# A change to a kernel

A Trainium2 kernel in Tile. Each change is traced through the code before it is run; then its result is given, and at the end why.

## The inputs

From the reference program:

~~~python
D_MODEL = 1024
BATCH = 1
SEQ = 512
DEPTH = 1
GRID_W = 64
CTX_LEN = 256
HEAD_DIM = 64
ATTN_HEADS = 8
ATTN_KV_HEADS = 2
GQA_GROUP = ATTN_HEADS // ATTN_KV_HEADS
RET_HEADS = 8
ATTN_WIDTH = ATTN_HEADS * HEAD_DIM
KV_WIDTH = ATTN_KV_HEADS * HEAD_DIM
RET_WIDTH = RET_HEADS * HEAD_DIM
MIX_WIDTH = ATTN_WIDTH + RET_WIDTH
IN_PROJ_WIDTH = ATTN_WIDTH + 2 * KV_WIDTH + 4 * RET_WIDTH
SPLITS = (ATTN_WIDTH, ATTN_WIDTH + KV_WIDTH, ATTN_WIDTH + 2 * KV_WIDTH,
          ATTN_WIDTH + 2 * KV_WIDTH + RET_WIDTH, ATTN_WIDTH + 2 * KV_WIDTH + 2 * RET_WIDTH,
          ATTN_WIDTH + 2 * KV_WIDTH + 3 * RET_WIDTH)
FFN_HIDDEN = -(-8 * D_MODEL // (3 * 256)) * 256
N_MOD = 6
QBLOCK = 128
RET_CHUNK = 128
ROPE_BASE = 10000.0
ATTN_SCALE = HEAD_DIM ** -0.5
EPS = 1e-6
N_MIXERS = 2
N_HY_LAYERS = (DEPTH + N_MIXERS - 1) // N_MIXERS
N_ML_LAYERS = DEPTH // N_MIXERS
SHORT_W = 3
HY_EMB_BANDS = 16
HY_EMB_DIM = 1 + 2 * HY_EMB_BANDS
HY_FILTER_WIDTH = 64
ML_HEADS = 4
def setup_inputs(seed=0):
    out = dict(first_inputs(seed))
    for name, value in second_inputs(seed + 1).items():
        if name != "x":
            out[name + "_2"] = value
    return out
def setup_inputs(seed=0):
    import zlib
    import numpy as np
    out = dict(_drawn_inputs(seed))
    spreads = {}
    factors = {'g_post_mix': 3.685,
     'g_pre_ffn': 2.929,
     'g_post_ffn': 3.753,
     'q_norm_g': 8.0,
     'k_norm_g': 8.0,
     'mod_b_2': 3.708,
     'norm_g_2': 8.0,
     'final_g_2': 19.845,
     'hy_b_in_2': 8.0,
     'hy_sc_b_2': 8.0,
     'hy_f_b1_2': 8.0,
     'hy_f_b2_2': 8.0,
     'hy_f_b3_2': 7.363,
     'hy_freq_2': 8.0,
     'hy_b_out_2': 200.0,
     'ffn_conv_b_2': 58.98}
    for name, (base, spread) in spreads.items():
        noise = np.random.default_rng([zlib.crc32(name.encode()), seed]).standard_normal(out[name].shape)
        drawn = base * np.exp(spread * noise) if base else spread * noise
        out[name] = jnp.asarray(drawn.astype(out[name].dtype))
    for name, factor in factors.items():
        out[name] = (out[name] * factor).astype(out[name].dtype)
    return out
~~~

## The kernel

This version passes the check below. Parts that the changes do not touch are left out, as marked.

~~~python
import math
from contextlib import ExitStack
import numpy as np
import concourse.bass as bass
from concourse import mybir
from concourse.masks import make_identity
F32 = mybir.dt.float32
F32R = mybir.dt.float32r
AF = mybir.ActivationFunctionType
ALU = mybir.AluOpType
AX = mybir.AxisListType
PSUM = bass.MemoryType.PSUM
DRAM = bass.MemoryType.DRAM
D = 1024
N = 512
NCTX = 256
KD = 8
FH = 2816
EPS = 1e-6
C1 = 6.28125
C2 = 2.0 * math.pi - C1
MAGIC = 12582912.0
PI_LO = 3.1415925
NT4 = 28
NFR = 5
FOFF = 0
FA = lambda i: 2 if i < 35 else 0
NEND = 6*17-12-70+2
NT2 = 12
PARTS1 = ((0, 6), (6, 11))
PARTS2 = ((0, 6), (6, 11))
def build(ctx, tc, d):
    nc = tc.nc
    V, A, G, PE = nc.vector, nc.scalar, nc.gpsimd, nc.tensor
    uid = [0]
    def nm(s):
        uid[0] += 1
        return f"{s}_{uid[0]}"
    const = ctx.enter_context(tc.tile_pool(name="const", bufs=1))
    tmp = ctx.enter_context(tc.tile_pool(name="tmp", bufs=2))
    dram = ctx.enter_context(tc.tile_pool(name="dram", bufs=1, space=DRAM))
    psp = ctx.enter_context(tc.tile_pool(name="psp", bufs=2, space=PSUM))
    def t4(shape, dt=F32):
        return tmp.tile(shape, dt, tag="t4", name=nm("t4"), bufs=NT4)
    def t2(shape, dt=F32):
        return tmp.tile(shape, dt, tag="t2", name=nm("t2"), bufs=NT2)
    def sm(shape, dt=F32):
        return tmp.tile(shape, dt, tag="sm", name=nm("sm"), bufs=12)
    def pa2():
        return psp.tile([128, 2, 512], F32, tag="pa", name=nm("pa"), bufs=2)
    def pb():
        return psp.tile([128, 512], F32, tag="pb", name=nm("pb"), bufs=3)
    def pg():
        return psp.tile([128, 512], F32, tag="pg", name=nm("pg"), bufs=1)
    def f(ap):
        return ap.bitcast(F32)
    def split(hi, lo, src):
        A.activation(hi, src, AF.Copy)
        V.tensor_tensor(lo, src, f(hi), op=ALU.subtract)
    def wload(view, shape, own=True):
        raw = tmp.tile(shape, F32, tag="raw", name=nm("raw"), bufs=4)
        nc.sync.dma_start(out=raw, in_=view)
        if own:
            hi = tmp.tile(shape, F32R, tag="hi", name=nm("hi"), bufs=4)
            lo = tmp.tile(shape, F32R, tag="lo", name=nm("lo"), bufs=4)
        else:
            hi, lo = t4(shape, F32R), t4(shape, F32R)
        split(hi, lo, raw)
        return hi, lo
    def mm3(ps, pairs, start=True, stop=True):
        ops = ([(a, c) for a, b, c, e in pairs] + [(a, e) for a, b, c, e in pairs]
               + [(b, c) for a, b, c, e in pairs])
        for i, (l, r) in enumerate(ops):
            PE.matmul(ps, l, r, start=start and i == 0, stop=stop and i == len(ops) - 1)
    def bcl(a, n):
        return a.rearrange("p (m o) -> p m o", o=1).to_broadcast([a.shape[0], a.shape[1], n])
    def hchunks(n):
        his, los = [], []
        for _ in range(n):
            a = t4([128, 2, 512], F32R)
            his.append(a[:, 0])
            los.append(a[:, 1])
        return his, los
    ident = const.tile([128, 128], F32, name="ident")
    make_identity(nc, ident)
    mhalf = const.tile([128, 8], F32, name="mhalf")
    G.memset(mhalf, -0.5)
    def rstd(out, ms):
        G.tensor_scalar(out, ms, 1.0, EPS, op0=ALU.mult, op1=ALU.add)
        G.tensor_tensor(out, out, mhalf[:, :out.shape[-1]], op=ALU.pow)
    tabs = {}
    def load_tabs(i0, i1):
        raws = {}
        for i in range(i0, i1):
            raws[i] = t2([128, 4, 128])
            nc.sync.dma_start(out=raws[i], in_=d["k_tab"][:, 4 * i:4 * i + 4])
        return raws
    def split_tabs(raws):
        for i, raw in raws.items():
            hl = t4([128, 2, 4, 128], F32R)
            split(hl[:, 0], hl[:, 1], raw)
            tabs[i] = hl
    def tb(i):
        return tabs[i // 4][:, 0, i % 4], tabs[i // 4][:, 1, i % 4]
    def load_tok(src, eng=None):
        t = t4([128, 1024])
        (eng or nc.sync).dma_start(out=t, in_=src)
        return t
    vrows = t2([128, 4, 128])
    nc.sync.dma_start(out=vrows, in_=d["p_rows"].rearrange("(b p) e -> p b e", p=128))
    cols = const.tile([128, 512], F32, name="cols")
# ... lines 112 to 115 left out
    def col(key, i=0, w=1):
        return cols[:, _ROWS[key] + i:_ROWS[key] + i + w]
# ... lines 118 to 120 left out
    sel12 = const.tile([12, 12, 32], F32, name="sel12")
    V.tensor_copy(sel12, ident[:12, :12].rearrange("p (a o) -> p a o", o=1).to_broadcast([12, 12, 32]))
    cm = const.tile([128, 2, 8, 32], F32, name="cm")
    V.memset(cm, 0.0)
    csl = const.tile([128, 24], F32, name="csl")
# ... lines 126 to 129 left out
    modc = const.tile([128, 2, 48], F32, name="modc")
    modcc = const.tile([128, 16], F32, name="modcc")
    msave = dram.tile([2, 12, 512], F32, name="msave")
    def fr(shape):
        return tmp.tile(shape, F32, tag="fr", name=nm("fr"), bufs=NFR)
    def mod_round(blk, r):
        w = d["w_mod"] if blk == 0 else d["mod_w_2"]
        ps = pg()
        for h in range(2):
            for k in range(8):
                o = 2048 * r + 1024 * h
                if blk + r > 0:
                    raws = [fr([128, 512]) for _ in range(2)]
                    for g in range(2):
                        nc.sync.dma_start(out=raws[g], in_=w[128 * k:128 * k + 128, o + 512 * g:o + 512 * g + 512])
                else:
                    n = 8 * h + k
                    raw = t4([128, 1024]) if n > 11 else tmp.tile([128, 1024], F32, tag=("raw", "hi", "lo")[n % 3],
                                                                  name=nm("raw"), bufs=4)
                    nc.sync.dma_start(out=raw, in_=w[128 * k:128 * k + 128, o:o + 1024])
                    raws = [raw[:, 0:512], raw[:, 512:1024]]
                for g in range(4):
                    PE.matmul(ps[32 * g:32 * g + 32, 256 * h:256 * h + 256], cm[:, blk, k],
                              raws[g // 2][:, 256 * (g % 2):256 * (g % 2) + 256], start=k == 0, stop=False,
                              tile_position=(0, 32 * g))
                if k == 7:
                    if h == 0:
                        br = fr([12, 512])
                        nc.sync.dma_start(out=br, in_=d["b_mod"] if blk == 0 else d["mod_b_2"])
                    for g in range(4):
                        PE.matmul(ps[32 * g:32 * g + 32, 256 * h:256 * h + 256], sel12[:, 4 * r + 2 * h + g // 2],
                                  br[:, 256 * (g % 2):256 * (g % 2) + 256], start=False, stop=True,
                                  tile_position=(0, 32 * g))
                if blk + r > 0 or n % 2 == 1:
                    yield
        ms = fr([128, 512])
        V.tensor_copy(ms, ps)
        pt = pg()
        for q in range(4):
            PE.transpose(pt[:, 128 * q:128 * q + 128], ms[:, 128 * q:128 * q + 128], ident)
        src = pt.rearrange("p (h q g e) -> p h g q e", h=2, q=2, g=4)
        def put(dst, j):
            for h in range(2):
                V.tensor_copy(dst[:, 8 * h:8 * h + 8].rearrange("p (g q) -> p g q", g=4), src[:, h, :, :, j])
        put(modc[:, blk, 16 * r:16 * r + 16], 0)
        if blk == 0 and r == 0:
            put(modcc, 1)
        if r > 0:
            for h in range(2):
                dst = msave[blk, 4 * r + 2 * h:4 * r + 2 * h + 2].rearrange("a (b e) -> (a b) e", b=2)
                nc.sync.dma_start(out=dst, in_=ms[0:128:32, 256 * h:256 * h + 256])
        yield
    def make_gate(blk, i, gpost):
        dst = t4([128, 1024])
        src = msave[blk, 2 * i:2 * i + 2].rearrange("a e -> (a e)")
        nc.sync.dma_start(out=dst, in_=src.partition_broadcast(128))
        if gpost is not None:
            G.tensor_tensor(dst, dst, gpost, op=ALU.mult)
        return dst
    scol = const.tile([128, 5, 8], F32, name="scol")
    def make_scale(i, sc, gk, g0=0):
        V.scalar_tensor_tensor(scol[:, i], sc, 1.0, col(gk, g0, 8), op0=ALU.add, op1=ALU.mult)
    wor = []
    def load_wor(ch2):
        t = t4([128, 2, 512])
        for h in range(2):
            src = d["hy_f_wout_2"].rearrange("k (w n) -> k w n", w=2)[:, :, 512 * ch2:512 * ch2 + 512]
            nc.sync.dma_start(out=t[64 * h:64 * h + 64], in_=src)
        wor.append(t)
# ... lines 199 to 201 left out
    negt = const.tile([128, 4], F32, name="negt")
# ... lines 203 to 207 left out
    for _ in range(6):
# ... lines 209 to 231 left out
        V.tensor_scalar(kq, kq, MAGIC, None, op0=ALU.subtract)
# ... lines 233 to 245 left out
    kspec = dram.tile([128, 4, 4, 2, 256], F32, name="kspec")
    ones = const.tile([128, 32], F32, name="ones")
    V.memset(ones, 1.0)
    FC = [0, 1, 2, 3]
    FCN = {2: 4, 3: 5}
    FS = [6, 7, 8, 9]
    FSN = {2: 10, 3: 11}
    def fwd_terms(part, name):
        base, neg = (FC, FCN) if part == 0 else (FS, FSN)
        r0 = 0 if name[0] == "P" else 1
        r1 = r0 + 2
        return [(base[r0], r0), (neg[r1] if name[1:] else base[r1], r1)]
    sinv = const.tile([128, 8], F32, name="sinv")
    f_ab, f_in = {}, {}
    def filter_in(q):
        wo = t4([128, 2, 2, 256], F32R)
        split(wo[:, 0], wo[:, 1], wor[q // 2][:, :, 256 * (q % 2):256 * (q % 2) + 256])
        win_ = t4([128, 4, 256])
        for r in range(4):
            A.activation(win_[:, r], delta[:, 256 * q:256 * q + 256], AF.Exp, scale=negt[:, r:r + 1])
        f_in[q] = wo, win_
# ... lines 267 to 300 left out
    def filter_dft(q):
        ab = f_ab.pop(q)
        kb = [t4([128, 2, 2, 256]) for _ in range(2)]
        def tr(ps, part, tpart, name):
            mm3(ps, [(tb(ti)[0], tb(ti)[1], ab[r][:, 0, part], ab[r][:, 1, part]) for ti, r in fwd_terms(tpart, name)])
        for i, (pn_, qn_) in enumerate((("P", "Q"), ("P'", "Q'"))):
            ps = pa2()
            for part in range(2):
                o = slice(256 * part, 256 * part + 256)
                tr(ps[:, 0, o], part, part, pn_)
                tr(ps[:, 1, o], part, part if i == 0 else 1 - part, qn_)
            qs_ = t2([128, 512])
            if i == 0:
                A.activation(qs_, ps[:, 1], AF.Copy)
            else:
                A.activation(qs_[:, 0:256], ps[:, 1, 0:256], AF.Copy)
                A.activation(qs_[:, 256:512], ps[:, 1, 256:512], AF.Copy, scale=-1.0)
            for n, op in enumerate((ALU.add, ALU.subtract)):
                V.tensor_tensor(kb[n][:, i].rearrange("p a e -> p (a e)"), ps[:, 0], qs_, op=op)
        for n in range(2):
            nc.sync.dma_start(out=kspec[:, q, 2 * n:2 * n + 2], in_=kb[n])
    for _ in first:
        pass
    make_scale(0, modc[:, 0, 8:16], "g_pre_mix")
    make_scale(1, modcc[:, 8:16], "g_pre_mix")
    def fillers():
        yield from mod_round(0, 1)
        yield from mod_round(0, 2)
        make_scale(2, modc[:, 0, 32:40], "g_pre_ffn")
        for r in range(3):
            yield from mod_round(1, r)
        make_scale(3, modc[:, 1, 8:16], "norm_g", 0)
        make_scale(4, modc[:, 1, 32:40], "norm_g", 8)
        yield
    filler = fillers()
    def fill(n=1):
        with tc.high_priority(offset=-FOFF):
            for _ in range(n):
                next(filler, None)
    class NormT:
        def __init__(self, scale, bias, hi, lo):
            self.scale, self.bias, self.hi, self.lo, self.xh = scale, bias, hi, lo, {}
        def tile(self, t, src, keep=True):
            ss = sm([128, 2])
            xn = t4([128, 1024]) if keep else src
            junk = tmp.tile([128, 1024], F32, tag="junk", name=nm("junk"), bufs=1)
            A.activation(junk, src, AF.Square, scale=1.0 / 32, accum_out=ss[:, 0:1])
            rstd(ss[:, 1:2], ss[:, 0:1])
            V.tensor_scalar(xn, src, ss[:, 1:2], None, op0=ALU.mult)
            self.xh[t] = xn
        def pair(self, t):
            scale, bias = self.scale, self.bias
            o = slice(128 * (t - 1), 128 * (t - 1) + 256)
            for c0 in range(0, 8, 2):
                ps = pb()
                for c in range(c0, c0 + 2):
                    for u in range(2):
                        p0 = 256 * (c - c0) + 128 * u
                        PE.transpose(ps[:, p0:p0 + 128], self.xh[t - 1 + u][:, 128 * c:128 * c + 128], ident)
                hf = t2([128, 512])
# ... lines 361 to 368 left out
    for _ in range(4):
# ... lines 370 to 382 left out
    for t in range(2):
        ntc.tile(t, tok_in["ctx", t], keep=False)
    h_hi, h_lo = hchunks(8)
    nt = NormT(scol[:, 0], modc[:, 0, 0:8], h_hi, h_lo)
    for t in range(4):
        nt.tile(t, tok_in["x", t], keep=False)
# ... lines 389 to 392 left out
    nc.sync.dma_start(out=rope, in_=d["k_rope"])
    pbc = const.tile([128, 144], F32, name="pbc")
    nc.sync.dma_start(out=pbc, in_=d["p_bcast"].partition_broadcast(128))
    qkg = pbc[:, 0:128].rearrange("p (a e) -> p a e", a=2)
    ropeg = t4([128, 2, 2, 4, 64])
    for s in range(2):
        for e in range(2):
            G.tensor_tensor(ropeg[:, s, e], rope[:, e],
                            qkg[:, s].rearrange("p (o e) -> p o e", o=1).to_broadcast([128, 4, 64]), op=ALU.mult)
    rpos = const.tile([128, 4], F32, name="rpos")
    nc.sync.dma_start(out=rpos, in_=d["k_rpos"])
    lg = const.tile([128, 2, 8], F32, name="lg")
    A.activation(lg, pbc[:, 128:144].rearrange("p (a e) -> p a e", a=2), AF.Exp)
    V.tensor_scalar(lg, lg, -1.0, None, op0=ALU.mult)
    qdec = const.tile([128, 8, 2], F32, name="qdec")
    kdec = const.tile([128, 8, 2], F32, name="kdec")
    for i in range(2):
        A.activation(qdec[:, :, i], lg[:, i], AF.Exp, scale=rpos[:, i:i + 1])
        A.activation(kdec[:, :, i], lg[:, i], AF.Exp, scale=rpos[:, 2 + i:3 + i])
    V.tensor_scalar(kdec, kdec, 0.125, None, op0=ALU.mult)
    cdec = const.tile([128, 8], F32, name="cdec")
    for i in range(2):
        s = slice(64 * i, 64 * i + 64)
        A.activation(cdec[s], lg[s, i], AF.Exp, scale=128.0)
    dm = t2([128, 4, 128])
    nc.sync.dma_start(out=dm, in_=d["k_dist"])
    mask = t4([128, 8, 128])
    for h in range(8):
        mt = t2([128, 2, 128])
        for i in range(2):
            A.activation(mt[:, i], dm[:, i], AF.Exp, scale=lg[:, i, h:h + 1])
        G.tensor_tensor(mt, mt, dm[:, 2:4], op=ALU.mult)
        G.tensor_tensor(mask[:, h], mt[:, 0], mt[:, 1], op=ALU.add)
    win = d["w_in"].rearrange("(k p) n -> p k n", p=128)
    def proj(c0, w, toks):
        out = {}
        big = [pa2(), pa2()]
        for t in toks:
            out[t] = pb() if t in ("c0", "c1") else big[t // 2][:, t % 2]
        ks = 1024 // w
        for k0 in range(0, 8, ks):
            wh, wl = wload(win[:, k0:k0 + ks, c0:c0 + w], [128, ks, w])
            for t in toks:
                xh, xl, u = (c_hi, c_lo, int(t[1])) if t in ("c0", "c1") else (h_hi, h_lo, t)
                s = slice(128 * u, 128 * u + 128)
                mm3(out[t][:, :w], [(xh[k0 + k][:, s], xl[k0 + k][:, s], wh[:, k], wl[:, k]) for k in range(ks)],
                    start=k0 == 0, stop=k0 + ks == 8)
        return out
    def stage(ps, w):
        st_ = [t4([128, 2, w]) for _ in range(2)]
        for t in ORD:
            A.activation(st_[t // 2][:, t % 2], ps[t][:, :w], AF.Copy)
        for t in range(4):
            ps[t] = st_[t // 2][:, t % 2]
    ORD = (0, 3, 1, 2)
    def rope_apply(out, src, cosb, sinb, nh):
        s3 = src.rearrange("p (h e) -> p h e", h=nh)
        bc = lambda a: a.rearrange("p (o e) -> p o e", o=1).to_broadcast([128, nh, 64])
        a = t2([128, nh, 64])
        b = t2([128, nh, 64])
        V.tensor_tensor(a, s3, bc(cosb), op=ALU.mult)
        V.tensor_tensor(b, s3, bc(sinb), op=ALU.mult)
        G.tensor_tensor(out[:, :, 0:32], a[:, :, 0:32], b[:, :, 32:64], op=ALU.subtract)
        G.tensor_tensor(out[:, :, 32:64], b[:, :, 0:32], a[:, :, 32:64], op=ALU.add)
    def T4(dst, src_of, eng=None):
        pt = pb()
        for c in range(4):
            PE.transpose(pt[:, 128 * c:128 * c + 128], src_of(c), ident)
        A.activation(dst, pt.rearrange("p (c e) -> p c e", c=4), AF.Copy)
    ALLT = ["c0", "c1", 0, 1, 2, 3]
# ... lines 463 to 468 left out
    kT = [t4([128, 4, 256]) for _ in range(2)]
# ... lines 470 to 473 left out
    kfb = {}
    cur = [None]
    def state_step(s, cf, cb):
# ... lines 477 to 486 left out
        V.tensor_tensor(dec.rearrange("p (h e) -> p h e", h=8), cur[0].rearrange("p (h e) -> p h e", h=8),
                        bcl(cdec, 64), op=ALU.mult)
        if s < 4:
            cur[0] = t2([128, 512])
            V.tensor_tensor(cur[0], dec, ps, op=ALU.add)
            A.activation(stn(s - 1)[0:64], cur[0][0:64], AF.Copy)
            A.activation(stn(4 - s)[64:128], cur[0][64:128], AF.Copy)
        else:
            V.tensor_tensor(stn(3)[0:64], dec[0:64], ps[0:64], op=ALU.add)
            V.tensor_tensor(stn(0)[64:128], dec[64:128], ps[64:128], op=ALU.add)
    for ta, tb_, steps in (("c0", "c1", (0, 1)), (0, 3, (2,)), (1, 2, (3, 4))):
        for t in (ta, tb_):
            ps = pk[t]
            kfb[t] = t4([128, 8, 2, 64])
            if t in ("c0", "c1"):
                for i in range(2):
                    V.tensor_tensor(kfb[t][:, :, i], ps.rearrange("p (h e) -> p h e", h=8), bcl(kdec[:, :, i], 64), op=ALU.mult)
            else:
                kn = t2([128, 8, 64])
                rope_apply(kn, ps, rope[:, 0, t], rope[:, 1, t], 8)
                for i in range(2):
                    G.tensor_tensor(kfb[t][:, :, i], kn, bcl(kdec[:, :, i], 64), op=ALU.mult)
                T4(kT[t // 2][:, :, 128 * (t % 2):128 * (t % 2) + 128],
                   lambda c: kn[:, 2 * c:2 * c + 2].rearrange("p h e -> p (h e)"))
        for i, s in enumerate(steps):
            state_step(s, ta if i == 0 else tb_, tb_ if i == 0 else ta)
    pq = proj(768, 512, [0, 1, 2, 3])
    stage(pq, 512)
    qn, qT, qfT = {}, {}, {}
    for t in range(4):
        qn_ = t2([128, 8, 64])
        rope_apply(qn_, pq[t], rope[:, 0, t], rope[:, 1, t], 8)
        qT[t] = t2([128, 4, 128])
        T4(qT[t], lambda c: qn_[:, 2 * c:2 * c + 2].rearrange("p h e -> p (h e)"))
        qfb = t4([128, 8, 2, 64])
        for i in range(2):
            G.tensor_tensor(qfb[:, :, i], qn_, bcl(qdec[:, :, i], 64), op=ALU.mult)
        qfT[t] = t4([128, 8, 128])
        for hh in range(2):
            T4(qfT[t][:, 4 * hh:4 * hh + 4], lambda c: qfb[:, 4 * hh + c].rearrange("p i e -> p (i e)"))
    rhl = [t4([128, 2, 4, 128], F32R) for _ in range(4)]
    r_hi = [lambda t, c=c: rhl[t][:, 0, c] for c in range(4)]
    r_lo = [lambda t, c=c: rhl[t][:, 1, c] for c in range(4)]
    pg_ = proj(2304, 512, [0, 1, 2, 3])
    sgate = [t4([128, 2, 512]) for _ in range(2)]
    for t in range(4):
        A.activation(sgate[t // 2][:, t % 2], pg_[t], AF.Silu)
    ams, pos = {}, {}
    def r_score(t):
        am = t4([128, 8, 128])
        for hh in range(2):
            pt = pb()
            for c in range(4):
                p0 = 64 * hh
                PE.matmul(pt[:, 128 * c:128 * c + 128], kT[t // 2][p0:p0 + 64, c, 128 * (t % 2):128 * (t % 2) + 128],
                          qT[t][p0:p0 + 64, c], start=True, stop=True)
            V.tensor_tensor(am[:, hh:8:2], pt.rearrange("p (c e) -> p c e", c=4), mask[:, hh:8:2], op=ALU.mult)
        ams[t] = am
    def r_out(t):
        po = pb()
        for h in range(8):
            s = slice(64 * h, 64 * h + 64)
            PE.matmul(po[:, s], ams[t][:, h], vr[t // 2][:, t % 2, s], start=True, stop=False)
            PE.matmul(po[:, s], qfT[t][:, h], stn(t)[:, s], start=False, stop=True)
        o3 = po.rearrange("p (h e) -> p h e", h=8)
        mu = sm([128, 3, 8])
        V.tensor_reduce(mu[:, 0], o3, axis=AX.X, op=ALU.add)
        V.tensor_scalar(mu[:, 0], mu[:, 0], 1.0 / 64, None, op0=ALU.mult)
        oc = t2([128, 8, 64])
        V.tensor_tensor(oc, o3, bcl(mu[:, 0], 64), op=ALU.subtract)
        sq = t2([128, 8, 64])
        A.activation(sq, oc, AF.Square, scale=0.125)
        V.tensor_reduce(mu[:, 1], sq, axis=AX.X, op=ALU.add)
        rstd(mu[:, 2], mu[:, 1])
        sg = sgate[t // 2][:, t % 2]
        G.tensor_tensor(oc, oc, bcl(mu[:, 2], 64), op=ALU.mult)
        V.tensor_tensor(sg, sg, oc.rearrange("p h e -> p (h e)"), op=ALU.mult)
    def r_trans(t):
        sg = sgate[t // 2][:, t % 2]
        pt = pb()
        for c in range(4):
            PE.transpose(pt[:, 128 * c:128 * c + 128], sg[:, 128 * c:128 * c + 128], ident)
        hl = rhl[t]
        p3 = pt.rearrange("p (c e) -> p c e", c=4)
        A.activation(hl[:, 0], p3, AF.Copy)
        V.tensor_tensor(hl[:, 1], p3, f(hl[:, 0]), op=ALU.subtract)
    akT = [[t4([128, 2, 384], F32R) for _ in range(2)] for _ in range(2)]
    av = [t4([128, 3, 2, 128], F32R) for _ in range(2)]
    pkv = proj(512, 256, ALLT)
    kvs = t4([128, 4, 256])
    for t in range(4):
        A.activation(kvs[:, t], pkv[t][:, :256], AF.Copy)
    kvc = t2([128, 2, 256])
    for i in range(2):
        A.activation(kvc[:, i], pkv[ALLT[i]][:, :256], AF.Copy)
    def akv(src, t0, n):
        k4 = src[:, :, 0:128].rearrange("p t (h e) -> p t h e", h=2)
        ss = sm([128, 2, 8])
        sq = t2([128, 4, 128])[:, 0:n]
        A.activation(sq, src[:, :, 0:128], AF.Square, scale=0.125)
        V.tensor_reduce(ss[:, 0, 0:2 * n], sq.rearrange("p t (h e) -> p (t h) e", h=2), axis=AX.X, op=ALU.add)
        rstd(ss[:, 1, 0:2 * n], ss[:, 0, 0:2 * n])
        kn = t2([128, 4, 2, 64])[:, 0:n]
        rs = ss[:, 1, 0:2 * n]
        if t0 == 0:
            V.tensor_tensor(kn, k4, qkg[:, 1].rearrange("p (t h e) -> p t h e", t=1, h=1).to_broadcast([128, n, 2, 64]),
                            op=ALU.mult)
        else:
            bc = lambda e: ropeg[:, 1, e].rearrange("p t (h e) -> p t h e", h=1).to_broadcast([128, 4, 2, 64])
            a = t2([128, 4, 2, 64])
            b = t2([128, 4, 2, 64])
            V.tensor_tensor(a, k4, bc(0), op=ALU.mult)
            V.tensor_tensor(b, k4, bc(1), op=ALU.mult)
            G.tensor_tensor(kn[:, :, :, 0:32], a[:, :, :, 0:32], b[:, :, :, 32:64], op=ALU.subtract)
            G.tensor_tensor(kn[:, :, :, 32:64], b[:, :, :, 0:32], a[:, :, :, 32:64], op=ALU.add)
        kf = t2([128, 8, 64])[:, 0:2 * n]
        V.tensor_tensor(kf, kn.rearrange("p t h e -> p (t h) e"), bcl(rs, 64), op=ALU.mult)
        for t in range(n):
            kk = t2([128, 2, 2, 2, 64], F32R)
            kt = kf[:, 2 * t:2 * t + 2]
            A.activation(kk[:, :, 0], kt.rearrange("p h (o e) -> p h o e", o=1).to_broadcast([128, 2, 2, 64]), AF.Copy)
            V.tensor_tensor(kk[:, :, 1], kt.rearrange("p h (o e) -> p h o e", o=1).to_broadcast([128, 2, 2, 64]),
                            f(kk[:, :, 0]), op=ALU.subtract)
            pt = pb()
            for g in range(2):
                for l in range(2):
                    o = 256 * g + 128 * l
                    PE.transpose(pt[:, o:o + 128], f(kk[:, g, l]).rearrange("p i e -> p (i e)"), ident)
            u = t0 + t
            for g in range(2):
                A.activation(akT[g][u // 3][:, :, 128 * (u % 3):128 * (u % 3) + 128],
                             pt[:, 256 * g:256 * g + 256].rearrange("p (l e) -> p l e", l=2), AF.Copy)
            vps = src[:, t, 128:256].rearrange("p (h e) -> p h e", h=2)
            va = av[u // 3][:, u % 3]
            A.activation(va[:, :, 0:64], vps, AF.Copy)
            V.tensor_tensor(va[:, :, 64:128], vps, f(va[:, :, 0:64]), op=ALU.subtract)
    r_score(0)
    r_score(1)
    r_out(0)
    r_score(2)
    r_out(1)
    r_score(3)
    r_out(2)
    r_trans(0)
    r_out(3)
    r_trans(1)
    akv(kvc, 0, 2)
    r_trans(2)
    akv(kvs, 2, 4)
    r_trans(3)
    fill(12)
    aqT = [t4([128, 2, 512], F32R) for _ in range(4)]
    paq = proj(0, 512, [0, 1, 2, 3])
    stage(paq, 512)
    def aq(t):
        ps = paq[t]
        ss = sm([128, 2, 8])
        sq = t2([128, 512])
        A.activation(sq, ps, AF.Square, scale=0.125)
        V.tensor_reduce(ss[:, 0], sq.rearrange("p (h e) -> p h e", h=8), axis=AX.X, op=ALU.add)
        rstd(ss[:, 1], ss[:, 0])
        qn_ = t2([128, 8, 64])
        rope_apply(qn_, ps, ropeg[:, 0, 0, t], ropeg[:, 0, 1, t], 8)
        qf = t2([128, 8, 64])
        V.tensor_tensor(qf, qn_, bcl(ss[:, 1], 64), op=ALU.mult)
        qs = t4([128, 8, 128], F32R)
        A.activation(qs[:, :, 0:64], qf, AF.Copy)
        V.tensor_tensor(qs[:, :, 64:128], qf, f(qs[:, :, 0:64]), op=ALU.subtract)
        for hh in range(2):
            pt = pb()
            for c in range(4):
                PE.transpose(pt[:, 128 * c:128 * c + 128], f(qs[:, 4 * hh + c]), ident)
            for c2 in range(2):
                A.activation(aqT[2 * hh + c2][:, :, 128 * t:128 * t + 128],
                             pt[:, 256 * c2:256 * c2 + 256].rearrange("p (c e) -> p c e", c=2), AF.Copy)
    for t in range(4):
        aq(t)
    def rowvec(key):
        t = t4([128, 1024])
        nc.sync.dma_start(out=t, in_=d[key].partition_broadcast(128))
        return t
    m_hi, m_lo = hchunks(4)
    att = {}
    steps = [(h, qh, u) for h in range(8) for qh in range(2) for u in range(2)]
    pns, pTs = {}, {}
    def a_score(h, qh, u):
        g, t = h // 4, 2 * qh + u
        s2 = pa2()
        for kh in range(2):
            for l in range(2):
                PE.matmul(s2[:, kh, 0:384], aqT[h // 2][:, h % 2, 128 * t:128 * t + 128], akT[g][kh][:, l],
                          start=l == 0, stop=l == 1)
        mx = sm([128, 4])
        V.tensor_reduce(mx[:, 0:1], s2[:, :, 0:384], axis=AX.XY, op=ALU.max)
        V.tensor_scalar(mx[:, 1:2], mx[:, 0:1], -0.125, None, op0=ALU.mult)
        pn = t4([128, 2, 384])
        A.activation(pn, s2[:, :, 0:384], AF.Exp, bias=mx[:, 1:2], scale=0.125, accum_out=mx[:, 2:3])
        V.reciprocal(mx[:, 3:4], mx[:, 2:3])
        G.tensor_scalar(pn, pn, mx[:, 3:4], 1.0, op0=ALU.mult, op1=ALU.mult)
        pns[h, qh, u] = pn
    def a_trans(h, qh, u):
        if u == 0:
            pTs[h, qh] = [[t4([128, 3, 256], F32R) for _ in range(2)] for _ in range(2)]
        pT = pTs[h, qh]
        pn = pns.pop((h, qh, u))
        for kh in range(2):
            pt = pb()
            for c in range(3):
                PE.transpose(pt[:, 128 * c:128 * c + 128], pn[:, kh, 128 * c:128 * c + 128], ident)
            p3 = pt[:, :384].rearrange("p (c e) -> p c e", c=3)
            o = slice(128 * u, 128 * u + 128)
            A.activation(pT[kh][0][:, :, o], p3, AF.Copy)
            V.tensor_tensor(pT[kh][1][:, :, o], p3, f(pT[kh][0][:, :, o]), op=ALU.subtract)
    def a_out(h, qh):
        pT = pTs.pop((h, qh))
        if h % 2 == 0 and qh == 0:
            att[h // 2] = t2([128, 512])
        po = pb()[:, 0:256]
        n = 0
        for i in range(2):
            for kc in range(6):
                PE.matmul(po, av[kc // 3][:, kc % 3, h // 4], pT[kc // 3][i][:, kc % 3], start=n == 0, stop=n == 11)
                n += 1
        lo = t2([64, 256])
        A.activation(lo, po[64:128], AF.Copy)
        V.tensor_tensor(att[h // 2][64 * (h % 2):64 * (h % 2) + 64, 256 * qh:256 * qh + 256], po[0:64], lo, op=ALU.add)
        if h % 2 == 1 and qh == 1:
            split(m_hi[h // 2], m_lo[h // 2], att.pop(h // 2))
    LAG = 2
    for i in range(len(steps) + LAG + 1):
        if i < len(steps):
            a_score(*steps[i])
        if 0 <= i - LAG < len(steps):
            a_trans(*steps[i - LAG])
        if i - LAG - 1 >= 0 and steps[i - LAG - 1][2] == 1:
            a_out(*steps[i - LAG - 1][:2])
        fill(FA(i))
    fill(NEND)
    def at(a, t):
        return a(t) if callable(a) else a[:, 128 * t:128 * t + 128]
    def out_mm(ps, w, hi, lo, k0, t, nk):
        mm3(ps, [(at(hi[k0 + k], t), at(lo[k0 + k], t), w[0][:, k], w[1][:, k]) for k in range(2)],
            start=k0 == 0, stop=k0 + 2 == nk)
    def out_load(view, k, hf):
        return wload(view[:, k:k + 2, 512 * hf:512 * hf + 512], [128, 2, 512])
    def out_part(view, hi, lo, nk, n0, finish):
        for hf in range(2):
            big = pa2()
            po = [big[:, 0], big[:, 1]]
            if hf == 0:
                big = pa2()
                po += [big[:, 0], big[:, 1]]
            else:
                po += [pb(), pb()]
            for k0 in range(0, nk, 2):
                w = out_load(view, n0 + k0, hf)
                for t in range(4):
                    out_mm(po[t], w, hi, lo, k0, t, nk)
                if k0 % 4 == 2:
                    fill(2)
            for t in range(4):
                finish(t, hf, po[t])
    def out_last(view, hi, lo, nk, n0, finish):
        po = [[pb(), pb()], [pb(), pg()]]
        for p in range(2):
            if p == 1:
                for t in range(2):
                    big = pa2()
                    po.append([big[:, 0], big[:, 1]])
            for k0 in range(0, nk, 2):
                ws = [out_load(view, n0 + k0, hf) for hf in range(2)]
                for t in (2 * p, 2 * p + 1):
                    for hf in range(2):
                        out_mm(po[t][hf], ws[hf], hi, lo, k0, t, nk)
                if p == 1 and k0 in (0, 2):
                    finish(k0 // 2, po[k0 // 2])
        for t in (2, 3):
            finish(t, po[t])
    gate = make_gate(0, 2, rowvec("g_post_mix"))
    xt = [load_tok(d["x"][128 * t:128 * t + 128]) for t in range(4)]
    f_hi, f_lo = hchunks(8)
    nt0 = NormT(scol[:, 2], modc[:, 0, 24:32], f_hi, f_lo)
    xsave = dram.tile([512, 1024], F32, name="xsave")
    def finish(t, po):
        ss = sm([128, 4])
        for h in range(2):
            junk = t2([128, 512])
            A.activation(junk, po[h], AF.Square, scale=1.0 / 32, accum_out=ss[:, h:h + 1])
        V.tensor_scalar(ss[:, 2:3], ss[:, 0:1], ss[:, 1:2], EPS, op0=ALU.add, op1=ALU.add)
        G.tensor_tensor(ss[:, 3:4], ss[:, 2:3], mhalf[:, 0:1], op=ALU.pow)
        for h in range(2):
            o = slice(512 * h, 512 * h + 512)
            g_ = t2([128, 512])
            V.scalar_tensor_tensor(g_, po[h], ss[:, 3:4], gate[:, o], op0=ALU.mult, op1=ALU.mult)
            V.tensor_tensor(xt[t][:, o], xt[t][:, o], g_, op=ALU.add)
        nc.sync.dma_start(out=xsave[128 * t:128 * t + 128], in_=xt[t])
        nt0.tile(t, xt[t])
        if t == 1:
            nt0.pair(1)
    out_last(d["w_out"].rearrange("(k p) n -> p k n", p=128), m_hi + r_hi, m_lo + r_lo, 8, 0, finish)
    def up_pair(view, c0, hi, lo, ps):
        for k0 in range(0, 8, 4):
            wh, wl = wload(view[:, k0:k0 + 4, c0:c0 + 256], [128, 4, 256])
            for i in range(2):
                s = slice(128 * i, 128 * i + 128)
                mm3(ps[i], [(wh[:, k, s], wl[:, k, s], hi[k0 + k], lo[k0 + k]) for k in range(4)],
                    start=k0 == 0, stop=k0 == 4)
            if k0 == 0:
                fill(2)
        return ps
    def up_first(view, cs, hi, lo, pss, mid):
        ws = [[wload(view[:, k0:k0 + 4, c0:c0 + 256], [128, 4, 256]) for k0 in (0, 4)] for c0 in cs]
        for th in range(2):
            o = slice(256 * th, 256 * th + 256)
            for w, ps in zip(ws, pss):
                for i in range(2):
                    s = slice(128 * i, 128 * i + 128)
                    mm3(ps[i][:, o], [(w[k // 4][0][:, k % 4, s], w[k // 4][1][:, k % 4, s], hi[k][:, o], lo[k][:, o])
                                      for k in range(8)])
            if th == 0:
                mid()
    def pairs_ps():
        big = pa2()
        return [big[:, 0], big[:, 1]], [pb(), pb()]
    def ffn(hi, lo, w_up, w_dn, act, part_done, start, finish, parts, mid):
        upv = w_up.rearrange("(k p) n -> p k n", p=128)
        dnv = w_dn.rearrange("(k p) n -> p k n", p=128)
        for part, (p0, p1) in enumerate(parts):
            nch = 2 * (p1 - p0)
            hh, hl = [], []
            for jp in range(p0, p1):
                a_, b_ = hchunks(2)
                hh += a_
                hl += b_
                cs = (FH + 256 * jp, 256 * jp)
                pss = pairs_ps()
                if jp == 0:
                    up_first(upv, cs, hi, lo, pss, mid)
                else:
                    for c0, ps in zip(cs, pss):
                        up_pair(upv, c0, hi, lo, ps)
                if jp == 0:
                    fill(4)
                for i in range(2):
                    j = 2 * jp + i
                    act(j, pss[1][i], pss[0][i], hh[j - 2 * p0], hl[j - 2 * p0])
            if part == len(parts) - 1:
                fill(99)
                start()
                out_last(dnv, hh, hl, nch, 2 * p0, finish)
            else:
                out_part(dnv, hh, hl, nch, 2 * p0, part_done)
    def act1(j, ap, bp, oh, ol):
        s = t2([128, 512])
        A.activation(s, ap, AF.Silu)
        V.tensor_tensor(s, s, bp, op=ALU.mult)
        split(oh, ol, s)
    y, un = {}, {}
    u_hi, u_lo = [], []
    nt1 = NormT(scol[:, 3], modc[:, 1, 0:8], u_hi, u_lo)
    def part1(t, hf, ps):
        if hf == 0:
            y[t] = t4([128, 1024])
        A.activation(y[t][:, 512 * hf:512 * hf + 512], ps, AF.Copy)
    def start1():
        un["gate"] = make_gate(0, 5, rowvec("g_post_ffn"))
        un["x"] = [load_tok(xsave[128 * t:128 * t + 128]) for t in range(4)]
    def finish1(t, po):
        ss = sm([128, 2])
        for h in range(2):
            o = slice(512 * h, 512 * h + 512)
            V.tensor_tensor(y[t][:, o], po[h], y[t][:, o], op=ALU.add)
        junk = tmp.tile([128, 1024], F32, tag="junk", name=nm("junk"), bufs=1)
        A.activation(junk, y[t], AF.Square, scale=1.0 / 32, accum_out=ss[:, 0:1])
        rstd(ss[:, 1:2], ss[:, 0:1])
        V.scalar_tensor_tensor(y[t], y[t], ss[:, 1:2], un["gate"], op0=ALU.mult, op1=ALU.mult)
        V.tensor_tensor(y[t], un["x"][t], y[t], op=ALU.add)
        nc.sync.dma_start(out=xsave[128 * t:128 * t + 128], in_=y[t])
        nt1.tile(t, y[t])
# ... lines 866 to 873 left out
    cbias = const.tile([128, 24], F32, name="cbias")
    V.tensor_tensor(cbias, col("sc_w", 24, 24), col("hy_b_in", 0, 24), op=ALU.mult)
    V.tensor_tensor(cbias, cbias, col("sc_b", 0, 24), op=ALU.add)
    def hy_conv(ps, cidx, out):
        pr = t2([128, 512])
        A.activation(pr, ps, AF.Identity, bias=col("hy_b_in", cidx))
        A.activation(out, ps, AF.Identity, bias=cbias[:, cidx:cidx + 1], scale=col("sc_w", 24 + cidx))
        V.scalar_tensor_tensor(out[:, 1:512], pr[:, 0:511], col("sc_w", cidx), out[:, 1:512], op0=ALU.mult, op1=ALU.add)
        V.scalar_tensor_tensor(out[:, 0:511], pr[:, 1:512], col("sc_w", 48 + cidx), out[:, 0:511], op0=ALU.mult, op1=ALU.add)
    z = {}
    def hy_z(cp):
        cs = (1024 + 256 * cp, 2048 + 256 * cp)
        pss = pairs_ps()
        if cp == 0:
            up_first(hin, cs, u_hi, u_lo, pss, lambda: nt1.pair(3))
        else:
            for c0, ps in zip(cs, pss):
                up_pair(hin, c0, u_hi, u_lo, ps)
        z[cp] = t4([128, 2, 512])
        for i in range(2):
            c = 2 * cp + i
            a_ = t2([128, 512])
            hy_conv(pss[0][i], 8 + c, a_)
            b_ = t2([128, 512])
            hy_conv(pss[1][i], 16 + c, b_)
            V.tensor_tensor(z[cp][:, i], a_, b_, op=ALU.mult)
    o_hi, o_lo = [], []
    def hy_x0(cp):
        big = pa2()
        p0 = up_pair(hin, 256 * cp, u_hi, u_lo, [big[:, 0], big[:, 1]])
        h, l = hchunks(2)
        for i in range(2):
            c = 2 * cp + i
            a_ = t2([128, 512])
            hy_conv(p0[i], c, a_)
            V.tensor_tensor(a_, a_, z[cp][:, i], op=ALU.mult)
            split(h[i], l[i], a_)
        o_hi.extend(h)
        o_lo.extend(l)
    IC0, IC1, IC2, IC2N, IC3, IS0N, IS1N, IS2, IS2N, IS3, IS3N, IC1N = range(12, 24)
    def hy_long(cb):
# ... lines 915 to 927 left out
        def trz(ps, name):
            for pt_ in range(2):
                mm3(ps[:, 256 * pt_:256 * pt_ + 256],
                    [(tb(ti)[0], tb(ti)[1], zT[0][:, r], zT[1][:, r]) for ti, r in fwd_terms(pt_, name)])
        Z = [t4([128, 2, 512]) for _ in range(2)]
# ... lines 933 to 949 left out
        Y = [t4([128, 2, 2, 256]) for _ in range(2)]
# ... lines 951 to 960 left out
        E = []
# ... lines 962 to 975 left out
        for r in (0, 2, 1, 3):
            ps = pb()[:, 0:256]
            mm3(ps, [(tb(ti)[0], tb(ti)[1], src[:, 0, a_], src[:, 1, a_]) for ti, src, a_ in terms[r]])
            A.activation(yn[r // 2][:, r % 2], ps, AF.Copy)
        for c2 in range(2):
            c = 2 * cb + c2
            pt = pb()
            for r in range(4):
                PE.transpose(pt[:, 128 * r:128 * r + 128], yn[r // 2][:, r % 2, 128 * c2:128 * c2 + 128], ident)
            zb = t2([128, 512])
            G.tensor_scalar(zb, zc[:, c2], col("hy_bias", c), 0.0, op0=ALU.mult, op1=ALU.add)
            V.scalar_tensor_tensor(zc[:, c2].rearrange("p (m r) -> p r m", r=4), pt.rearrange("p (r m) -> p r m", r=4),
                                   sinv[:, c:c + 1], zb.rearrange("p (m r) -> p r m", r=4), op0=ALU.mult, op1=ALU.add)
    hy_z(0)
    hy_z(1)
    hy_long(0)
    hy_z(2)
    hy_long(1)
    hy_z(3)
    hy_long(2)
    hy_x0(0)
    hy_long(3)
    for cp in range(1, 4):
        hy_x0(cp)
    gate1 = make_gate(1, 2, None)
    bo = rowvec("hy_b_out_2")
    G.tensor_tensor(bo, bo, gate1, op=ALU.mult)
    xt = []
    for t in range(4):
        xt.append(load_tok(xsave[128 * t:128 * t + 128]))
        G.tensor_tensor(xt[t], xt[t], bo, op=ALU.add)
    f_hi, f_lo = hchunks(8)
    nt2 = NormT(scol[:, 4], modc[:, 1, 24:32], f_hi, f_lo)
    def finish_h(t, po):
        for h in range(2):
            o = slice(512 * h, 512 * h + 512)
            g_ = t2([128, 512])
            V.tensor_tensor(g_, po[h], gate1[:, o], op=ALU.mult)
            V.tensor_tensor(xt[t][:, o], xt[t][:, o], g_, op=ALU.add)
        nt2.tile(t, xt[t])
        if t == 1:
            nt2.pair(1)
    out_last(d["hy_w_out_2"].rearrange("(k p) n -> p k n", p=128), o_hi, o_lo, 8, 0, finish_h)
    def cw(tap, j):
        i = 22 * tap + j
        return col("conv_w", i) if i < 99 else col("conv_w2", i - 99)
    def act2(j, ap, gp, oh, ol):
        acc = t2([128, 512])
        A.activation(acc, gp, AF.Identity, bias=col("conv_b", j), scale=cw(4, j))
        a3 = acc.rearrange("p (r c) -> p r c", r=8)
        g3 = gp.rearrange("p (r c) -> p r c", r=8)
# ... lines 1027 to 1036 left out
        V.tensor_tensor(acc, acc, ap, op=ALU.mult)
# ... lines 1038 to 1040 left out
    def part2(t, hf, ps):
        o = slice(512 * hf, 512 * hf + 512)
        g_ = t2([128, 512])
        V.tensor_tensor(g_, ps, gate2[:, o], op=ALU.mult)
        G.tensor_tensor(xt[t][:, o], xt[t][:, o], g_, op=ALU.add)
    def finish2(t, po):
        for h in range(2):
            o = slice(512 * h, 512 * h + 512)
            g_ = t2([128, 512])
            V.tensor_tensor(g_, po[h], gate2[:, o], op=ALU.mult)
            V.tensor_tensor(xt[t][:, o], xt[t][:, o], g_, op=ALU.add)
        ss = sm([128, 2])
        junk = t4([128, 1024])
        A.activation(junk, xt[t], AF.Square, scale=1.0 / 32, accum_out=ss[:, 0:1])
        rstd(ss[:, 1:2], ss[:, 0:1])
        V.scalar_tensor_tensor(junk, xt[t], ss[:, 1:2], fg, op0=ALU.mult, op1=ALU.mult)
        nc.sync.dma_start(out=d["out"][128 * t:128 * t + 128], in_=junk)
    ffn(f_hi, f_lo, d["ffn_w_up_2"], d["ffn_w_down_2"], act2, part2, lambda: None, finish2, PARTS2, lambda: nt2.pair(3))
def _constants():
# ... lines 1060 to 1069 left out
    pos = np.concatenate([t[:, None], np.cos(bw), -np.sin(bw)], -1).astype(f4)
# ... lines 1071 to 1076 left out
    C, S = [], []
# ... lines 1078 to 1093 left out
_ROWS = {
# ... lines 1095 to 1097 left out
_SHAPES = {
# ... lines 1099 to 1130 left out
def kernel(**inputs):
# ... lines 1132 to 1136 left out
    for name, a in arrays.items():
        d[name[3:]] = nc.dram_tensor(name, a.shape, mybir.dt.from_np(a.dtype), kind="ExternalInput").ap()
    d["out"] = nc.dram_tensor("out_0", (N, D), F32, kind="ExternalOutput").ap()
# ... lines 1140 to 1144 left out
~~~

## The check

Each version is built for the chip and then run in the instruction-level simulator with its race detector on. The run must end, and the outputs must be finite and agree with the reference within bounds. A version can fail by a data race, a semaphore race, a deadlock, NaN or inf, wrong values, a read of memory that it has not written, or a refusal by the build. The simulator fills memory that was never written with NaN and refuses most reads of bytes that still belong to an earlier tile. Tile gives a tile its slot at its first write; tiles of one tag take their slots in the order in which the code first writes them, while other ready work may be reordered; a deadlock over slots is found when the kernel is built.

## Change 1, to the kernel above

~~~diff
--- before.py
+++ after.py
@@ -24,8 +24,8 @@
 NT4 = 28
 NFR = 5
 FOFF = 0
-FA = lambda i: 2 if i < 35 else 0
-NEND = 6*17-12-70+2
+NF1 = 55 - 12
+FH_ = 4
 NT2 = 12
 PARTS1 = ((0, 6), (6, 11))
 PARTS2 = ((0, 6), (6, 11))
@@ -167,6 +167,7 @@
         pt = pg()
         for q in range(4):
             PE.transpose(pt[:, 128 * q:128 * q + 128], ms[:, 128 * q:128 * q + 128], ident)
+        yield
         src = pt.rearrange("p (h q g e) -> p h g q e", h=2, q=2, g=4)
         def put(dst, j):
             for h in range(2):
@@ -327,9 +328,11 @@
         yield from mod_round(0, 1)
         yield from mod_round(0, 2)
         make_scale(2, modc[:, 0, 32:40], "g_pre_ffn")
-        for r in range(3):
+        yield from mod_round(1, 0)
+        make_scale(3, modc[:, 1, 8:16], "norm_g", 0)
+        yield
+        for r in range(1, 3):
             yield from mod_round(1, r)
-        make_scale(3, modc[:, 1, 8:16], "norm_g", 0)
         make_scale(4, modc[:, 1, 32:40], "norm_g", 8)
         yield
     filler = fillers()
@@ -399,6 +402,8 @@
         for e in range(2):
             G.tensor_tensor(ropeg[:, s, e], rope[:, e],
                             qkg[:, s].rearrange("p (o e) -> p o e", o=1).to_broadcast([128, 4, 64]), op=ALU.mult)
+            if s == 0:
+                G.tensor_scalar(ropeg[:, s, e], ropeg[:, s, e], 0.125, 0.0, op0=ALU.mult, op1=ALU.add)
     rpos = const.tile([128, 4], F32, name="rpos")
     nc.sync.dma_start(out=rpos, in_=d["k_rpos"])
     lg = const.tile([128, 2, 8], F32, name="lg")
@@ -505,7 +510,7 @@
                 kn = t2([128, 8, 64])
                 rope_apply(kn, ps, rope[:, 0, t], rope[:, 1, t], 8)
                 for i in range(2):
-                    G.tensor_tensor(kfb[t][:, :, i], kn, bcl(kdec[:, :, i], 64), op=ALU.mult)
+                    (V, G)[i].tensor_tensor(kfb[t][:, :, i], kn, bcl(kdec[:, :, i], 64), op=ALU.mult)
                 T4(kT[t // 2][:, :, 128 * (t % 2):128 * (t % 2) + 128],
                    lambda c: kn[:, 2 * c:2 * c + 2].rearrange("p h e -> p (h e)"))
         for i, s in enumerate(steps):
@@ -520,27 +525,24 @@
         T4(qT[t], lambda c: qn_[:, 2 * c:2 * c + 2].rearrange("p h e -> p (h e)"))
         qfb = t4([128, 8, 2, 64])
         for i in range(2):
-            G.tensor_tensor(qfb[:, :, i], qn_, bcl(qdec[:, :, i], 64), op=ALU.mult)
+            (V, G)[i].tensor_tensor(qfb[:, :, i], qn_, bcl(qdec[:, :, i], 64), op=ALU.mult)
         qfT[t] = t4([128, 8, 128])
         for hh in range(2):
             T4(qfT[t][:, 4 * hh:4 * hh + 4], lambda c: qfb[:, 4 * hh + c].rearrange("p i e -> p (i e)"))
     rhl = [t4([128, 2, 4, 128], F32R) for _ in range(4)]
     r_hi = [lambda t, c=c: rhl[t][:, 0, c] for c in range(4)]
     r_lo = [lambda t, c=c: rhl[t][:, 1, c] for c in range(4)]
-    pg_ = proj(2304, 512, [0, 1, 2, 3])
-    sgate = [t4([128, 2, 512]) for _ in range(2)]
-    for t in range(4):
-        A.activation(sgate[t // 2][:, t % 2], pg_[t], AF.Silu)
-    ams, pos = {}, {}
+    ams, ocs = {}, {}
     def r_score(t):
         am = t4([128, 8, 128])
+        pts = [pb(), pb()]
+        for c in range(4):
+            for hh in range(2):
+                p0 = 64 * hh
+                PE.matmul(pts[hh][:, 128 * c:128 * c + 128], kT[t // 2][p0:p0 + 64, c, 128 * (t % 2):128 * (t % 2) + 128],
+                          qT[t][p0:p0 + 64, c], start=True, stop=True, tile_position=(p0, 0))
         for hh in range(2):
-            pt = pb()
-            for c in range(4):
-                p0 = 64 * hh
-                PE.matmul(pt[:, 128 * c:128 * c + 128], kT[t // 2][p0:p0 + 64, c, 128 * (t % 2):128 * (t % 2) + 128],
-                          qT[t][p0:p0 + 64, c], start=True, stop=True)
-            V.tensor_tensor(am[:, hh:8:2], pt.rearrange("p (c e) -> p c e", c=4), mask[:, hh:8:2], op=ALU.mult)
+            V.tensor_tensor(am[:, hh:8:2], pts[hh].rearrange("p (c e) -> p c e", c=4), mask[:, hh:8:2], op=ALU.mult)
         ams[t] = am
     def r_out(t):
         po = pb()
@@ -558,6 +560,9 @@
         A.activation(sq, oc, AF.Square, scale=0.125)
         V.tensor_reduce(mu[:, 1], sq, axis=AX.X, op=ALU.add)
         rstd(mu[:, 2], mu[:, 1])
+        ocs[t] = oc, mu
+    def r_gate(t):
+        oc, mu = ocs.pop(t)
         sg = sgate[t // 2][:, t % 2]
         G.tensor_tensor(oc, oc, bcl(mu[:, 2], 64), op=ALU.mult)
         V.tensor_tensor(sg, sg, oc.rearrange("p h e -> p (h e)"), op=ALU.mult)
@@ -620,6 +625,8 @@
             va = av[u // 3][:, u % 3]
             A.activation(va[:, :, 0:64], vps, AF.Copy)
             V.tensor_tensor(va[:, :, 64:128], vps, f(va[:, :, 0:64]), op=ALU.subtract)
+    akv(kvc, 0, 2)
+    akv(kvs, 2, 4)
     r_score(0)
     r_score(1)
     r_out(0)
@@ -627,17 +634,11 @@
     r_out(1)
     r_score(3)
     r_out(2)
-    r_trans(0)
     r_out(3)
-    r_trans(1)
-    akv(kvc, 0, 2)
-    r_trans(2)
-    akv(kvs, 2, 4)
-    r_trans(3)
-    fill(12)
     aqT = [t4([128, 2, 512], F32R) for _ in range(4)]
     paq = proj(0, 512, [0, 1, 2, 3])
     stage(paq, 512)
+    aqn = {}
     def aq(t):
         ps = paq[t]
         ss = sm([128, 2, 8])
@@ -647,6 +648,9 @@
         rstd(ss[:, 1], ss[:, 0])
         qn_ = t2([128, 8, 64])
         rope_apply(qn_, ps, ropeg[:, 0, 0, t], ropeg[:, 0, 1, t], 8)
+        aqn[t] = qn_, ss
+    def aq_t(t):
+        qn_, ss = aqn.pop(t)
         qf = t2([128, 8, 64])
         V.tensor_tensor(qf, qn_, bcl(ss[:, 1], 64), op=ALU.mult)
         qs = t4([128, 8, 128], F32R)
@@ -659,8 +663,27 @@
             for c2 in range(2):
                 A.activation(aqT[2 * hh + c2][:, :, 128 * t:128 * t + 128],
                              pt[:, 256 * c2:256 * c2 + 256].rearrange("p (c e) -> p c e", c=2), AF.Copy)
+    aq(0)
+    aq(1)
+    aq_t(0)
+    aq(2)
+    aq_t(1)
+    aq(3)
+    aq_t(2)
+    aq_t(3)
+    pg_ = proj(2304, 512, [0, 1, 2, 3])
+    sgate = [t4([128, 2, 512]) for _ in range(2)]
     for t in range(4):
-        aq(t)
+        A.activation(sgate[t // 2][:, t % 2], pg_[t], AF.Silu)
+    r_gate(0)
+    r_gate(1)
+    r_gate(2)
+    r_gate(3)
+    r_trans(0)
+    r_trans(1)
+    r_trans(2)
+    r_trans(3)
+    fill(12)
     def rowvec(key):
         t = t4([128, 1024])
         nc.sync.dma_start(out=t, in_=d[key].partition_broadcast(128))
@@ -677,10 +700,9 @@
                 PE.matmul(s2[:, kh, 0:384], aqT[h // 2][:, h % 2, 128 * t:128 * t + 128], akT[g][kh][:, l],
                           start=l == 0, stop=l == 1)
         mx = sm([128, 4])
-        V.tensor_reduce(mx[:, 0:1], s2[:, :, 0:384], axis=AX.XY, op=ALU.max)
-        V.tensor_scalar(mx[:, 1:2], mx[:, 0:1], -0.125, None, op0=ALU.mult)
+        V.tensor_reduce(mx[:, 1:2], s2[:, :, 0:384], axis=AX.XY, op=ALU.max, negate=True)
         pn = t4([128, 2, 384])
-        A.activation(pn, s2[:, :, 0:384], AF.Exp, bias=mx[:, 1:2], scale=0.125, accum_out=mx[:, 2:3])
+        A.activation(pn, s2[:, :, 0:384], AF.Exp, bias=mx[:, 1:2], accum_out=mx[:, 2:3])
         V.reciprocal(mx[:, 3:4], mx[:, 2:3])
         G.tensor_scalar(pn, pn, mx[:, 3:4], 1.0, op0=ALU.mult, op1=ALU.mult)
         pns[h, qh, u] = pn
@@ -720,8 +742,7 @@
             a_trans(*steps[i - LAG])
         if i - LAG - 1 >= 0 and steps[i - LAG - 1][2] == 1:
             a_out(*steps[i - LAG - 1][:2])
-        fill(FA(i))
-    fill(NEND)
+        fill(NF1 * (i + 1) // 35 - NF1 * i // 35)
     def at(a, t):
         return a(t) if callable(a) else a[:, 128 * t:128 * t + 128]
     def out_mm(ps, w, hi, lo, k0, t, nk):
@@ -742,8 +763,6 @@
                 w = out_load(view, n0 + k0, hf)
                 for t in range(4):
                     out_mm(po[t], w, hi, lo, k0, t, nk)
-                if k0 % 4 == 2:
-                    fill(2)
             for t in range(4):
                 finish(t, hf, po[t])
     def out_last(view, hi, lo, nk, n0, finish):
@@ -791,8 +810,6 @@
                 s = slice(128 * i, 128 * i + 128)
                 mm3(ps[i], [(wh[:, k, s], wl[:, k, s], hi[k0 + k], lo[k0 + k]) for k in range(4)],
                     start=k0 == 0, stop=k0 == 4)
-            if k0 == 0:
-                fill(2)
         return ps
     def up_first(view, cs, hi, lo, pss, mid):
         ws = [[wload(view[:, k0:k0 + 4, c0:c0 + 256], [128, 4, 256]) for k0 in (0, 4)] for c0 in cs]
@@ -825,13 +842,10 @@
                 else:
                     for c0, ps in zip(cs, pss):
                         up_pair(upv, c0, hi, lo, ps)
-                if jp == 0:
-                    fill(4)
                 for i in range(2):
                     j = 2 * jp + i
                     act(j, pss[1][i], pss[0][i], hh[j - 2 * p0], hl[j - 2 * p0])
             if part == len(parts) - 1:
-                fill(99)
                 start()
                 out_last(dnv, hh, hl, nch, 2 * p0, finish)
             else:
@@ -986,17 +1000,12 @@
             G.tensor_scalar(zb, zc[:, c2], col("hy_bias", c), 0.0, op0=ALU.mult, op1=ALU.add)
             V.scalar_tensor_tensor(zc[:, c2].rearrange("p (m r) -> p r m", r=4), pt.rearrange("p (r m) -> p r m", r=4),
                                    sinv[:, c:c + 1], zb.rearrange("p (m r) -> p r m", r=4), op0=ALU.mult, op1=ALU.add)
-    hy_z(0)
-    hy_z(1)
-    hy_long(0)
-    hy_z(2)
-    hy_long(1)
-    hy_z(3)
-    hy_long(2)
-    hy_x0(0)
-    hy_long(3)
-    for cp in range(1, 4):
-        hy_x0(cp)
+    order = [(hy_z, 0), (hy_z, 1), (hy_long, 0), (hy_z, 2), (hy_long, 1), (hy_z, 3), (hy_long, 2), (hy_x0, 0), (hy_long, 3),
+             (hy_x0, 1), (hy_x0, 2), (hy_x0, 3)]
+    for fn, i in order:
+        fn(i)
+        fill(FH_)
+    fill(99)
     gate1 = make_gate(1, 2, None)
     bo = rowvec("hy_b_out_2")
     G.tensor_tensor(bo, bo, gate1, op=ALU.mult)
~~~

### Trace

1. The hunks, in order.
   - Constants: `FA`, `NEND` go; `NF1 = 43`, `FH_ = 4` come.
   - `mod_round`: a `yield` between the transposes into `pt` (tag `pg`, one bank) and `put`.
   - `fillers`: `make_scale(3)` moves to just after `mod_round(1, 0)`, with its own `yield`.
   - `ropeg[:, 0]` is scaled by 0.125 on GpSimd.
   - `kfb`, `qfb`: the i=0 product moves to VectorE.
   - `r_score`: two `pb` tiles, row tiles interleaved, explicit `tile_position`.
   - `r_out` is cut into `r_out` and `r_gate`; `oc` (t2) and `mu` (sm) live longer.
   - `akv` moves before `r_score`; `proj(2304)`, `sgate`, `r_gate`, `r_trans` move after the `aq` work.
   - `aq` is cut into `aq` and `aq_t`.
   - `a_score`: `negate=True`, and no scale in Exp.
   - The `fill` calls leave `out_part`, `up_pair` and `ffn`; new ones come in attention and in the hyena list.

2. Filler count. For blk+r > 0 a round yields at all 16 (h,k) trips, once after the transposes and once at the end: 18. `mod_round(0,1)` takes nexts 1–18 and `(0,2)` 19–36. Next 37 runs `make_scale(2)` and enters `(1,0)`, which ends at 54. Next 55 runs `make_scale(3)` and stops at the new `yield`.

   Calls: `fill(12)`, then `NF1 * (i + 1) // 35 - NF1 * i // 35` for i = 0..34 (32 steps + LAG + 1 = 35). Trip 0 gives 43//35 = 1, trip 17 gives 774//35 − 731//35 = 22 − 20 = 2, trip 34 gives 43 − 1462//35 = 43 − 41 = 2. The sum telescopes to 43, so the total is 55, exactly the new boundary.

3. Are consumers served by 55? `make_gate(0, 2)` reads msave rows 4–5, written in round (0,1). `nt0` uses `modc[:, 0, 24:32]` (round 1) and `scol[:, 2]` (next 37). `make_gate(0, 5)` in `start1` reads rows 10–11 from round (0,2), so dropping `fill(99)` before `start()` does no harm. `nt1` uses `scol[:, 3]` and `modc[:, 1, 0:8]`, complete at 55.

   The rest is 18 + 18 + 1 = 37 nexts; the hyena list supplies 12 × 4 = 48, then `fill(99)`. Both precede `gate1 = make_gate(1, 2, None)`, and `nt2` with `scol[:, 4]` follows.

4. Can the single `pg` bank lock up? `ps` holds it over a round's yields, and `pt` now holds it over one more. The other printed user is `out_last` with `[pb(), pg()]`. The first two `out_last` calls come after next 55, when `mod_round(1,1)` has not been entered and `pt` has its last read in `put`. The third comes after `fill(99)`. Rounds now run open during `hy_z`, `hy_x0` (printed: `pa2`, `pb`) and `hy_long`, part of which is left out (lines 915–927, 933–975); its printed PSUM use is `pb`. No printed line takes `pg` there.

   In `first`, the added yield is drained by `for _ in first: pass` before `make_scale(0, ...)` reads modc.

5. `fr`, five slots: `br` lives from h=0,k=7 to h=1,k=7, two raws per trip, then `ms`. At h=1,k=7 that is three live; the new yield leaves only `ms` live. No lock.

6. `r_score`. `kT[...][64:128]` and `qT[t][64:128]` both start at partition 64, so row tile (64, 0) agrees with the operands. Two row tiles may run at once; could both write one bank? The Trainium skill's PSUM page says different row tiles must not access the same bank at the same time. `pts[hh]` gives each row tile its own bank, and reuse of a `pb` slot passes through the VectorE multiply into `am`. Each matmul is `start=True, stop=True` on its own columns, so clearing the bank's bits loses no sum. Two `pb` tiles plus `po` fit three slots.

7. t4 slots, 28, now that `akv` comes earlier. Live at `r_score(1)`: h 8, ropeg 1, mask 1, kT 2, qfT 4, vr 2 and the states about 2 (four pieces of 2 KiB) make 20. akT 4 and av 2 make 26; kvs died at its last `akv` read. `am0` and `am1` make 28. That is exactly the limit, if `vr` and `stn` are t4 and the tables are not held; the lines that decide (463–473 and the table loading) are left out.

   Are the six table tiles held here? At the last old `qfb` the printed tiles were already these 20, the context chunks (about 4), `qfb` and one stage tile, 26 in all; six more would exceed 28 in the passing kernel. So they cannot all be resident.

   At `akv` u=3 the live set is 20 + kvs + 3 + 3 = 27. After `r_out(0)`, `am0` and `qfT[0]` go, and kT[0] went after `r_score(1)`, so `am2` finds room. After `r_out(3)` about 15 remain; aqT 4, stage 2 and two `qs` make 23, and sgate 2 replaces stage. `rhl` comes after h's last read in `proj(2304)`. There is no margin, but the printed count closes.

8. t2 slots, 12. During `akv`: qT 4 plus `kn`, `a`, `b`, `kf`, `kk` is at most 9–10. During `aq`: four `oc`, up to two `qn_`, `a`, `b`, `qf` or `sq` is at most 9. The `r_gate` calls read `oc` later without needing a new t2 tile. sm: four `mu` plus up to three `ss` against 12.

9. PSUM in the new order: `pkv`'s two `pb` tiles are copied to `kvc` and its `pa` tiles to `kvs` before `akv`. `paq` is emptied by `stage`, so `proj(2304)` gets both `pa` slots, then Silu empties them.

10. Names. `sgate` is a closure variable of `build`, assigned before the first `r_gate(0)`. `ocs` and `aqn` are filled before their pops: aq(0), aq(1), aq_t(0), aq(2), aq_t(1), aq(3), aq_t(2), aq_t(3). `r_trans(t)` reads `sg` after `r_gate(t)` wrote it. The removed `pos` has no printed reader in `build`. akT and av are written before `a_score` and `a_out`; `rhl` before `out_last`.

11. Scale. `ropeg[:, 0]` feeds only `aq`; keys use `ropeg[:, 1]` and `qkg[:, 1]`. The factor 0.125 is a power of two, so scores come out already scaled. The RMS factor uses the unscaled `ps`, so it is unaffected. Exp then needs bias −max without scale. `mx[:, 1:2]` is written by the reduce; `mx[:, 0:1]` is no longer written, nor read by any printed line. Would `negate=True` mean anything but the negated result? The Trainium skill does not say. The natural reading gives −max, and any finite shift cancels through the reciprocal unless Exp overflows or underflows.

12. Engine legality: the in-place `G.tensor_scalar` on `ropeg` and the G/V products touch SBUF only. The VectorE products on `kfb` and `qfb` have two SBUF inputs starting at partition 0, so no quadrant mismatch. Tile tracks the accesses, so `ropeg`'s multiply then scale is ordered on the same tile.

13. Weighing. No fault is certain on the printed lines. The tightest points are the t4 count of 28 (step 7) and the open `pg` tile over `hy_long` (step 4); either would show as a slot deadlock. The riskiest new access is the `scol[:, 3]` and `pg` hand-over, closed by `NF1 = 55 - 12` landing exactly on the new `yield`. The forecast is a pass, with deadlock the likeliest miss.

Verdict before the run: it passes the check (chance of passing: 80 in 100).

### Result

The version passed the check.

## Why change 1 passed

A near version read memory that it had not written, or went out of bounds:

~~~text
RuntimeError: Attempt to read data for sbuf tensor scol_97 (id: 16) accessed memory that's uninitialized
~~~

From that version to this one (the hunks that bear on the fault; 10 others are left out):

~~~diff
--- before.py
+++ after.py
@@ -25,5 +25,5 @@
 NFR = 5
 FOFF = 0
-NF1 = 17 * 3 - 12
+NF1 = 55 - 12
 FH_ = 4
 NT2 = 12
@@ -168,4 +168,5 @@
         for q in range(4):
             PE.transpose(pt[:, 128 * q:128 * q + 128], ms[:, 128 * q:128 * q + 128], ident)
+        yield
         src = pt.rearrange("p (h q g e) -> p h g q e", h=2, q=2, g=4)
         def put(dst, j):
@@ -328,7 +329,9 @@
         yield from mod_round(0, 2)
         make_scale(2, modc[:, 0, 32:40], "g_pre_ffn")
-        for r in range(3):
+        yield from mod_round(1, 0)
+        make_scale(3, modc[:, 1, 8:16], "norm_g", 0)
+        yield
+        for r in range(1, 3):
             yield from mod_round(1, r)
-        make_scale(3, modc[:, 1, 8:16], "norm_g", 0)
         make_scale(4, modc[:, 1, 32:40], "norm_g", 8)
         yield
~~~

The most breakable place is the filler count. `NormT` receives `scol[:, 3]`, which only `make_scale(3, modc[:, 1, 8:16], "norm_g", 0)` writes, and the first layer's tail now has no fill before `nt1` needs it. The printed `nt1.pair(3)` runs inside `hy_z(0)`, before that loop's first `fill(FH_)`.

In this version a later round yields 18 times, so `mod_round(1, 0)` ends at next 54. Next 55 runs the scale and stops at the new `yield`. `fill(12)` plus the telescoping `fill(NF1 * (i + 1) // 35 - NF1 * i // 35)` with `NF1 = 55 - 12` gives exactly 55.

The near version had 17 yields a round and `17 * 3 - 12`, so 51 nexts in all. That finished `mod_round(1, 0)` and its `modc`, but `make_scale(3)` stood after the rounds (1, 1) and (1, 2), at next 86. The message names `scol_97` as uninitialized, which fits. It does not name the reading instruction; likely it is `nt1`'s pair.

The passing kernel before the change spent 12 + 70 + 22 = 104 nexts by `fill(NEND)`, so slot 3, at next 86, was written in time; its later `fill(99)` before `start()` found the generator already spent. The rule comes from the code's order and the message: a consumer written before its producer is not held back for it.

On a chip. No chip run of this version is shown, and a pass in the simulator leaves that open.

The trace in hindsight. The forecast was right. Steps 2 and 3 decided it: 18 yields a round, 55 nexts spent, `scol[:, 3]` written at the 55th, 37 nexts left against 48 plus `fill(99)`. Step 7's t4 total rested on left-out lines (the table loading, `vr`, the states), and step 4's `pg` claim on unseen parts of `hy_long`; the pass settles both for this build. Step 11 guessed what `negate=True` yields; the pass shows the outputs agree in the simulator.

To carry over. When work runs from a generator advanced by counted calls, recount its yields after moving, adding or removing a fill or yield, and check that the next which writes each value comes before the code that first reads it, not just that the round computing its input has ended.
